# A change to a kernel

A Trainium2 kernel in Tile. Each change is traced through the code before it is run; then its result is given, and at the end why.

## The inputs

From the reference program:

~~~python
D_MODEL = 1024
BATCH = 1
SEQ = 2048
DEPTH = 1
HEAD_DIM = 64
ATT_WIDTH = D_MODEL // 2
N_ATT_HEADS = ATT_WIDTH // HEAD_DIM
DIL_PATTERNS = ((128, 1), (512, 4), (2048, 16))
POOL_WIDTH = D_MODEL - ATT_WIDTH
POOL_WINDOWS = (2, 4, 8, 16)
N_POOL_GROUPS = len(POOL_WINDOWS)
POOL_GROUP_DIM = POOL_WIDTH // N_POOL_GROUPS
IN_WIDTH = 3 * ATT_WIDTH + POOL_WIDTH
MIX_WIDTH = ATT_WIDTH + POOL_WIDTH
D_FF = ((8 * D_MODEL // 3 + 127) // 128) * 128
CONV_WIDTH = 3
PLE_DIM = 256
EPS = 1e-6
kernel_name = "hybrid_dilated_attn_multiscale_pool_block"
_drawn_inputs = setup_inputs
def setup_inputs(seed: int = 0) -> dict:
    key = jax.random.key(seed)
    ks = jax.random.split(key, 20)
    f32 = jnp.float32
    def nrm(k, shape, scale):
        return jax.random.normal(k, shape, f32) * scale
    return {
        "x": nrm(ks[0], (BATCH, SEQ, D_MODEL), 1.0),
        "p": nrm(ks[1], (DEPTH, BATCH, SEQ, PLE_DIM), 1.0),
        "ln_mix": 1.0 + nrm(ks[2], (DEPTH, D_MODEL), 0.02),
        "w_in": nrm(ks[3], (DEPTH, D_MODEL, IN_WIDTH), D_MODEL ** -0.5),
        "pool_w": nrm(ks[4], (DEPTH, N_POOL_GROUPS, POOL_GROUP_DIM, POOL_GROUP_DIM), POOL_GROUP_DIM ** -0.5),
        "pool_scale": 1.0 + nrm(ks[5], (DEPTH, POOL_WIDTH), 0.1),
        "w_out": nrm(ks[6], (DEPTH, MIX_WIDTH, D_MODEL), MIX_WIDTH ** -0.5),
        "ln_ffn": 1.0 + nrm(ks[7], (DEPTH, D_MODEL), 0.02),
        "w_up": nrm(ks[8], (DEPTH, D_MODEL, 2 * D_FF), D_MODEL ** -0.5),
        "conv_w": nrm(ks[9], (DEPTH, CONV_WIDTH, 2 * D_FF), CONV_WIDTH ** -0.5),
        "conv_b": nrm(ks[10], (DEPTH, 2 * D_FF), 0.02),
        "w_down": nrm(ks[11], (DEPTH, D_FF, D_MODEL), D_FF ** -0.5),
        "ln_ple": 1.0 + nrm(ks[12], (DEPTH, D_MODEL), 0.02),
        "w_ple_gate": nrm(ks[13], (DEPTH, D_MODEL, D_MODEL), D_MODEL ** -0.5),
        "w_ple": nrm(ks[14], (DEPTH, PLE_DIM, D_MODEL), PLE_DIM ** -0.5),
        "ln_final": 1.0 + nrm(ks[15], (D_MODEL,), 0.02),
    }
def setup_inputs(seed=0):
    import zlib
    import numpy as np
    out = dict(_drawn_inputs(seed))
    spreads = {}
    factors = {'ln_mix': 4.524, 'ln_ffn': 4.694, 'conv_b': 4.798, 'ln_ple': 8.0, 'ln_final': 2.861}
    for name, (base, spread) in spreads.items():
        noise = np.random.default_rng([zlib.crc32(name.encode()), seed]).standard_normal(out[name].shape)
        drawn = base * np.exp(spread * noise) if base else spread * noise
        out[name] = __import__('jax').numpy.asarray(drawn.astype(out[name].dtype))
    for name, factor in factors.items():
        out[name] = (out[name] * factor).astype(out[name].dtype)
    return out
~~~

## The kernel

This version passes the check below. Parts that the changes do not touch are left out, as marked.

~~~python
import math
from contextlib import ExitStack
import concourse.bass as bass
import concourse.tile as tile
from concourse import mybir
from concourse.masks import make_identity
from concourse._compat import with_exitstack
F32 = mybir.dt.float32
F32R = mybir.dt.float32r
AF = mybir.ActivationFunctionType
ALU = mybir.AluOpType
PSUM = bass.MemoryType.PSUM
DRAM = bass.MemoryType.DRAM
P = 128
D = 1024
KD = D // P
S = 2048
H = 8
DH = 64
NPAIR = H // 2
FF = 2816
NF = FF // P
CH = 512
NCH = S // CH
NQ = S // P
PLE = 256
KP = PLE // P
# ... lines 28 to 31 left out
V_MIX, V_FFN, V_PLE, V_FIN = 0, 8, 16, 24
# ... lines 33 to 38 left out
def fp(ap):
    return ap.bitcast(F32)
def rdma(nc, dst, src):
    nc.sync.dma_start(fp(dst) if dst.dtype == F32R else dst, fp(src) if src.dtype == F32R else src)
# ... lines 43 to 45 left out
    def later(self, n, fn):
        self.todo.append([n, fn])
    def tick(self):
        due = []
        for e in self.todo:
            e[0] -= 1
            if e[0] <= 0:
                due.append(e)
        for e in due:
            self.todo.remove(e)
            e[1]()
    def flush(self):
        while self.todo:
            self.tick()
def split(nc, hi, lo, src, low=None):
    nc.scalar.copy(hi, src)
    (low or nc.gpsimd).tensor_tensor(lo, src, fp(hi), op=ALU.subtract)
def mm3(nc, ps, wh, wl, ah, al, first, last):
    nc.tensor.matmul(ps, wh, ah, start=first, stop=False)
    nc.tensor.matmul(ps, wh, al, start=False, stop=False)
    nc.tensor.matmul(ps, wl, ah, start=False, stop=last)
def rms_scale(nc, g, st, acc, n=CH):
    nj = n // P
    for j in range(nj):
        nc.tensor.matmul(st[:, j : j + 1], acc[:, j * P : (j + 1) * P], g.ones, start=True, stop=True)
    ms = g.tiny.tile([P, 4], F32, tag="ms", bufs=2, name="ms")
    nc.scalar.activation(ms[:, :nj], st[:, :nj], AF.Identity, bias=g.eps, scale=1.0 / D)
    pw = g.tiny.tile([P, 4], F32, tag="pw", bufs=8, name="pw")
    nc.gpsimd.tensor_tensor(pw[:, :nj], ms[:, :nj], g.mhalf[:, :nj], op=ALU.pow)
    return pw
def spread_prep(nc, g, pool, pw, n=CH):
    nj = n // P
    ph = g.tiny.tile([P, 4], F32R, tag="ph", bufs=2, name="ph")
    pl = g.tiny.tile([P, 4], F32, tag="pl", bufs=2, name="pl")
    nc.vector.tensor_copy(ph[:, :nj], pw[:, :nj])
    nc.vector.tensor_tensor(pl[:, :nj], pw[:, :nj], fp(ph[:, :nj]), op=ALU.subtract)
    dgs = []
    for part in (fp(ph), pl):
        dg = g.f32r_tile(pool).rearrange("p (a b) -> p a b", a=4)
        nc.vector.tensor_tensor(
            dg[:, :nj],
            g.ident[:, None, :].to_broadcast([P, nj, P]),
            part[:, :nj, None].to_broadcast([P, nj, P]),
            op=ALU.mult,
        )
        dgs.append(dg)
    return dgs
def spread(nc, pool, g, bc, dgs, n=CH):
    nj = n // P
    for i, dg in enumerate(dgs):
        nc.tensor.matmul(bc[:, :n], g.onesr, dg[:, :nj].rearrange("p a b -> p (a b)"), start=i == 0, stop=i == 1)
    if pool is None:
        return bc
    inv = pool.tile([P, CH], F32, tag="inv", bufs=1, name="inv")
    nc.scalar.copy(inv[:, :n], bc[:, :n])
    return inv
def add_square(nc, pool, acc, src, first, nsq=1):
# ... lines 103 to 109 left out
def normed(nc, g, hi, lo, src, inv, col, eng=None):
    gain = g.vec[:, col : col + 1]
    (eng or nc.vector).tensor_tensor(src, src, inv, op=ALU.mult)
    nc.scalar.activation(hi, src, AF.Copy, scale=gain)
    nc.vector.scalar_tensor_tensor(lo, src, gain, fp(hi), op0=ALU.mult, op1=ALU.subtract)
def phase_project(tc, g, xT, w_in, pool_w, rcnt):
    nc = tc.nc
    tk = g.ticker
    NZ, NV = 6, 3
    chunks = [(0, 256), (256, 256)] + [(t, CH) for t in range(CH, S, CH)]
    with ExitStack() as ctx:
        wres = ctx.enter_context(tc.tile_pool(name="a_w", bufs=1, reuse_waits="tile"))
        sb = ctx.enter_context(tc.tile_pool(name="a_sb", bufs=1, reuse_waits="tile"))
        psum = ctx.enter_context(tc.tile_pool(name="a_ps", bufs=6, space=PSUM, reuse_waits="tile"))
        psum1 = ctx.enter_context(tc.tile_pool(name="a_ps1", bufs=1, space=PSUM, reuse_waits="tile"))
        def small(name):
            return sb.tile([P, CH], F32, tag="raw", bufs=3, name=name)
# ... lines 127 to 129 left out
        def load_w(pool, grp, k, tag, bufs, low=None):
            raw = small(f"wr{grp}_{k}")
            nc.sync.dma_start(raw, w_in[k * P : (k + 1) * P, grp * 512 : (grp + 1) * 512])
            hi = pool.tile([P, 512], F32R, tag=tag + "h", bufs=bufs, name=f"wh{grp}_{k}")
            lo = pool.tile([P, 512], F32R, tag=tag + "l", bufs=bufs, name=f"wl{grp}_{k}")
            split(nc, hi, lo, raw, low)
            return hi, lo
# ... lines 137 to 140 left out
        held = {}
        def squares(c):
            t0, n = chunks[c]
            st = Shared()
            st.n, st.xs = n, []
            st.acc = sb.tile([P, CH], F32, tag="acc", name="acc")
# ... lines 147 to 152 left out
        def scale(st):
            pw = rms_scale(nc, g, psum1.tile([P, CH], F32, tag="st", name="st"), st.acc, st.n)
            st.dgs = spread_prep(nc, g, sb, pw, st.n)
        def spread_(st):
            st.inv = spread(nc, None, g, psum1.tile([P, CH], F32, tag="st", name="bc"), st.dgs, st.n)
            st.hn = []
        def norm_k(st, k):
            hi = sb.tile([P, CH], F32R, tag="hnh", bufs=KD, name=f"hnh{k}")
            lo = sb.tile([P, CH], F32R, tag="hnl", bufs=KD, name=f"hnl{k}")
# ... lines 162 to 169 left out
        raw = small("pw_raw")
# ... lines 171 to 173 left out
        for c, (t0, n) in enumerate(chunks):
            cs = slice(t0, t0 + n)
            final = c == len(chunks) - 1
            nxt = None
            for gi, grp in enumerate((0, 1, 2, 3) if not final else (0, 1, 3, 2)):
# ... lines 179 to 183 left out
                nt = 4 if grp != 2 else n // P
                ps = [psum.tile([P, CH], F32, tag="b1", name=f"z{c}_{grp}_{j}") for j in range(nt)]
                for k in range(KD):
                    low = nc.vector if n < CH and k % 2 else nc.gpsimd
# ... lines 188 to 193 left out
                    ah, al = cur.hn[k]
                    for j in range(nt):
                        js = slice(j * P, (j + 1) * P)
# ... lines 197 to 203 left out
                for j in range(nt):
                    pj = ps[j][:, :n]
                    if grp == 0:
                        hi, lo = zt("qh")[:, :n], zt("ql")[:, :n]
# ... lines 208 to 211 left out
                    elif grp == 1:
                        hi, lo = zt("kh")[:, :n], zt("kl")[:, :n]
# ... lines 214 to 227 left out
def pool_branch(nc, g, sb, psum, c, q, ps, t0, n, tail, rc, pw_h, pw_l, zt, final):
    HALO = 15
    w = WINDOWS[q]
    cs = slice(t0, t0 + n)
# ... lines 232 to 259 left out
    def finish(dh, dlo):
        py = psum.tile([P, CH], F32, tag="py", name="py")[:, :n]
        mm3(nc, py, pw_h[:, q, :], pw_l[:, q, :], dh, dlo, True, True)
        sc = g.vec[:, V_PS + q : V_PS + q + 1]
        hi, lo = zt("mh")[:, :n], zt("ml")[:, :n]
        nc.scalar.activation(hi, py, AF.Copy, scale=sc)
        nc.vector.scalar_tensor_tensor(lo, py, sc, fp(hi), op0=ALU.mult, op1=ALU.subtract)
        nc.gpsimd.dma_start(fp(g.mh[4 + q][:, cs]), fp(hi))
        nc.gpsimd.dma_start(fp(g.ml[4 + q][:, cs]), fp(lo))
    if q == 0:
        means()
    else:
        g.ticker.later(2 * q, means)
def phase_attention(tc, g, mx, near_b, far_b):
    nc = tc.nc
    NS = H * NQ
    with ExitStack() as ctx:
        sb = ctx.enter_context(tc.tile_pool(name="b_sb", bufs=1, reuse_waits="tile"))
        ps_s = ctx.enter_context(tc.tile_pool(name="b_s", bufs=1, space=PSUM, reuse_waits="tile"))
        ps_t = ctx.enter_context(tc.tile_pool(name="b_t", bufs=2, space=PSUM, reuse_waits="tile"))
        ps_o = ctx.enter_context(tc.tile_pool(name="b_o", bufs=1, space=PSUM, reuse_waits="tile"))
        heads, steps, groups, pairs = {}, {}, {}, {}
        def load_qk(h):
            t = heads[h] = Shared()
            pr, e = h // 2, h % 2
            rows = slice(DH * e, DH * e + DH)
            t.qhh = sb.tile([P, S], F32R, tag="qhh", bufs=2, name=f"qhh{h}")
            t.qll = sb.tile([P, S], F32R, tag="qll", bufs=2, name=f"qll{h}")
            t.ks = sb.tile([P, S], F32R, tag="ks", bufs=2, name=f"ks{h}")
            t.nb = sb.tile([P, 640], F32, tag="nb", bufs=2, name=f"nb{h}")
            t.fb = sb.tile([P, P], F32, tag="fb", bufs=2, name=f"fb{h}")
            for half in range(2):
                hs = slice(half * DH, half * DH + DH)
                rdma(nc, t.qhh[hs], g.qh[pr][rows, :])
                rdma(nc, t.ks[hs], (g.kh if half == 0 else g.kl)[pr][rows, :])
                rdma(nc, t.qll[hs], g.ql[pr][rows, :])
            nc.sync.dma_start(t.fb, far_b[h])
# ... lines 297 to 299 left out
            t.kr = t.ks.rearrange("p (i r) -> p r i", r=16)
        def load_v(h):
# ... lines 302 to 306 left out
            for q in range(4):
                v1 = sb.tile([P, 4, P], F32R, tag="v1", bufs=7, name=f"v1_{h}_{q}")
                v3 = sb.tile([P, 4, P], F32R, tag="v3", bufs=6, name=f"v3_{h}_{q}")
                rdma(nc, v1, near_v[:, 4 * q : 4 * q + 4, h, :])
                rdma(nc, v3, far_v[:, 4 * q : 4 * q + 4, h, :])
                t.v1.append(v1)
                t.v3.append(v3)
        def scores(s):
            h, n = divmod(s, NQ)
            if s % (2 * NQ) == 0:
                pt = pairs[h // 2] = Shared()
                pt.st1 = mx.tile([P, 2, 2, NQ], F32, tag="st1", bufs=2, name="st1")
                pt.st3 = mx.tile([P, 2, 2, 16], F32, tag="st3", bufs=2, name="st3")
                pt.s1 = mx.tile([P, S], F32, tag="s1", bufs=2, name="s1")
                pt.s3 = mx.tile([P, 16, P], F32, tag="s3", bufs=2, name="s3")
            t, pt, e = heads[h], pairs[h // 2], h % 2
# ... lines 323 to 332 left out
            qs = slice(n * P, (n + 1) * P)
            for qq, first in ((t.qhh, True), (t.qll, False)):
                for dst, c0, cw in parts:
                    nc.tensor.matmul(dst, qq[:, qs], t.ks[:, c0 : c0 + cw], start=first, stop=not first, skip_group_check=True)
# ... lines 337 to 342 left out
            nm1 = pt.st1[:, 0, e, n : n + 1]
            nm3 = pt.st3[:, 0, e, n : n + 1]
# ... lines 345 to 347 left out
            nc.vector.tensor_tensor_reduce(tt[:, 640:], fv, t.fb, 1.0, BIG, ALU.add, ALU.min, nm3)
            ee = sb.tile([P, 768], F32, tag="ee", bufs=2, name="ee")
            nc.scalar.activation(
                ee[:, 640 - w : 640], tt[:, 640 - w : 640], AF.Exp, bias=nm1, scale=-1.0, accum_out=pt.st1[:, 1, e, n : n + 1]
            )
            nc.scalar.activation(
                ee[:, 640:], tt[:, 640:], AF.Exp, bias=nm3, scale=-1.0, accum_out=pt.st3[:, 1, e, n : n + 1]
            )
            st = steps[s] = Shared()
            st.ee, st.nb = ee, nb
        def turn(s):
            st = steps[s]
            st.tp = ps_t.tile([P, 1024], F32, tag="t", name="tp")
            for b in range(5 - st.nb, 6):
                bs = slice(b * P, (b + 1) * P)
                nc.tensor.transpose(st.tp[:, bs], st.ee[:, bs], g.ident)
        def high(s):
            if s % 4 == 0:
                gr = groups[s // 4] = Shared()
                gr.h = sb.tile([P, 24, P], F32R, tag="pth", bufs=2, name="pth")
                gr.l = sb.tile([P, 24, P], F32R, tag="ptl", bufs=2, name="ptl")
            gr, st = groups[s // 4], steps[s]
            m = s % 4
            b0, b1 = 6 * m + 5 - st.nb, 6 * m + 6
            st.src = st.tp[:, (5 - st.nb) * P : 6 * P]
            st.dh = gr.h[:, b0:b1, :].rearrange("p a b -> p (a b)")
            st.dl = gr.l[:, b0:b1, :].rearrange("p a b -> p (a b)")
            nc.scalar.copy(st.dh, st.src)
        def low(s):
            st = steps.pop(s)
            nc.vector.tensor_tensor(st.dl, st.src, fp(st.dh), op=ALU.subtract)
        def near_pv(gi, kbs):
            gr, t, q0 = groups[gi], heads[gi // 4], 4 * (gi % 4)
            for kb in kbs:
# ... lines 382 to 387 left out
                for pt in (gr.h, gr.l):
                    nc.tensor.matmul(
                        gr.o1[:, lo_m * P : (hi_m + 1) * P],
                        t.v1[kt // 4][:, kt % 4, :],
                        pt[:, b0 : b1 + 1 : 5, :],
                        start=(kb == 0 and pt is gr.h),
                        stop=(last and pt is gr.l),
                        skip_group_check=True,
                    )
        def far_pv(gi, ms):
            gr, t = groups[gi], heads[gi // 4]
            for m in ms:
                dst = gr.o3[:, m * P : (m + 1) * P]
                vv = t.v3[gi % 4][:, m, :]
                nc.tensor.matmul(dst, vv, gr.h[:, 6 * m + 5, :], start=True, stop=False, skip_group_check=True)
                nc.tensor.matmul(dst, vv, gr.l[:, 6 * m + 5, :], start=False, stop=True, skip_group_check=True)
        def halves_sum(dst, o, e, copy, tail):
            ev = sb.tile([P, CH], F32, tag="ev", bufs=3, name="ev")
            copy(ev, o)
            ot = sb.tile([P, CH], F32, tag="ot", bufs=2, name="ot")
            mine = slice(DH * e, DH * e + DH)
            other = slice(DH * (1 - e), DH * (1 - e) + DH)
            (nc.scalar if tail else nc.sync).dma_start(ot[mine], ev[other])
            nc.gpsimd.tensor_tensor(dst, ev[mine], ot[mine], op=ALU.add)
        def values(gi, part):
            gr = groups[gi]
            h, q = divmod(gi, 4)
            pt, e = pairs[h // 2], h % 2
            mine = slice(DH * e, DH * e + DH)
            if part == 0:
                gr.o1 = ps_o.tile([P, CH], F32, tag="o1", name="o1")
                near_pv(gi, (0, -4))
            elif part == 1:
                gr.o3 = ps_o.tile([P, CH], F32, tag="o3", name="o3")
                near_pv(gi, (-1, -3))
                far_pv(gi, (0,))
            elif part == 2:
                near_pv(gi, (-2, 1))
                far_pv(gi, (1,))
# ... lines 427 to 439 stand in the diff
            for s in range(NS + 10):
                if s < NS:
                    h, n = divmod(s, NQ)
                    if n == 3 and h + 1 < H:
                        load_qk(h + 1)
                    if n == 14 and h + 1 < H:
                        load_v(h + 1)
                    scores(s)
                if 0 <= s - 1 < NS:
                    turn(s - 1)
                v = s - 6
                if 0 <= v < NS:
                    values(v // 4, v % 4)
                if 0 <= s - 1 < NS:
                    high(s - 1)
                if 0 <= s - 2 < NS:
                    low(s - 2)
                v = s - 10
                if 0 <= v < NS and v % 4 == 0:
                    values_end(v // 4)
                for pr in range(NPAIR):
# ... lines 461 to 467 stand in the diff
                            mix_products(nc, g, mx, pr, pairs[pr], c)
                        if s == base + 15 + 5 * c:
                            mix_store(nc, g, mx, pr, pairs[pr], c)
    return pairs[NPAIR - 1]
def mix_stats(nc, g, sb, psum, pr, pt):
    tp = psum.tile([P, CH], F32, tag="o3", name="tps")
# ... lines 474 to 482 stand in the diff
def mix_weights(nc, g, sb, pr, pt):
    sn, st3 = pt.sn, pt.st3
    def sm(name):
        return sb.tile([P, 2, 16], F32, tag=name, name=name)
    lo = sm("lo")
    nc.vector.tensor_tensor(lo, sn[:, 0], st3[:, 0], op=ALU.min)
    wts = sb.tile([P, 2, 2, 16], F32, tag="wts", name="wts")
    ex = sb.tile([P, 2, 2, 16], F32, tag="ex", name="ex")
    nc.gpsimd.tensor_tensor(ex[:, 0], lo, sn[:, 0], op=ALU.subtract)
    nc.gpsimd.tensor_tensor(ex[:, 1], lo, st3[:, 0], op=ALU.subtract)
    nc.scalar.activation(wts, ex, AF.Exp)
    d1, d3 = sm("d1"), sm("d3")
    nc.gpsimd.tensor_tensor(d1, wts[:, 0], sn[:, 1], op=ALU.mult)
    nc.gpsimd.tensor_tensor(d3, wts[:, 1], st3[:, 1], op=ALU.mult)
    nc.gpsimd.tensor_tensor(d1, d1, d3, op=ALU.add)
    rs = sm("rs")
# ... lines 499 to 505 stand in the diff
    cs = slice(c * CH, (c + 1) * CH)
    eng = nc.gpsimd if pr < NPAIR - 1 else nc.vector
    wb = []
    for a in range(2):
        w = sb.tile([P, CH], F32, tag=f"wb{a}", bufs=1, name=f"wb{a}")
        nc.sync.dma_start(
            w, g.wd[pr][2 * a : 2 * a + 2, None, cs].to_broadcast([2, DH, CH])
        )
        wb.append(w)
    m1 = sb.tile([P, CH], F32, tag="m1", bufs=1, name="m1")
    m3 = sb.tile([P, CH], F32, tag="m3", bufs=1, name="m3")
    eng.tensor_tensor(m1, pt.s1[:, cs], wb[0], op=ALU.mult)
    eng.tensor_tensor(
        m3.rearrange("p (i r) -> p i r", r=16),
        pt.s3.rearrange("p r i -> p i r")[:, c * 32 : c * 32 + 32, :],
        wb[1].rearrange("p (i r) -> p i r", r=16),
        op=ALU.mult,
    )
    eng.tensor_tensor(m1, m1, m3, op=ALU.add)
    pt.m1 = m1
def mix_store(nc, g, sb, pr, pt, c):
    cs = slice(c * CH, (c + 1) * CH)
    eng = nc.gpsimd if pr < NPAIR - 1 else nc.vector
    hi = sb.tile([P, CH], F32R, tag="ah", bufs=1, name="ah")
# ... lines 530 to 541 stand in the diff
        psum = ctx.enter_context(tc.tile_pool(name="c_ps1", bufs=4, space=PSUM, reuse_waits="tile"))
        def bank(name):
            return psum.tile([P, CH], F32, tag="b1", name=name)
        def bank2(name):
            return ps2.tile([P, 1024], F32, tag="b2", name=name)
        def load_w(src, name, low=None):
            raw = sb.tile([P, 1024], F32, tag="raw", bufs=2, name="r" + name)
            nc.sync.dma_start(raw, src)
            hi = sb.tile([P, 1024], F32R, tag="wh", bufs=NW, name="h" + name)
            lo = sb.tile([P, 1024], F32R, tag="wl", bufs=NW, name="l" + name)
            split(nc, hi, lo, raw, low)
            return hi, lo
# ... lines 554 to 575 stand in the diff
            lo = hnp.tile([P, CH], F32R, tag="hnl", bufs=16, name=f"hnl{c}_{k}")
            return hi, lo
        def load_mix(c, k):
            cs = slice(c * CH, (c + 1) * CH)
            mh = cb.tile([P, CH], F32R, tag="mh", bufs=8, name=f"mh{c}_{k}")
            ml = cb.tile([P, CH], F32R, tag="ml", bufs=8, name=f"ml{c}_{k}")
            rdma(nc, mh, g.mh[k][:, cs])
            rdma(nc, ml, g.ml[k][:, cs])
# ... lines 584 to 599 stand in the diff
            mix = {k: load_mix(c, k) for k in ks[:split_at]}
            acc = new_acc()
            hs, xs = [], []
            pss = []
            def part(grp, kk):
                for k in kk:
                    for j in range(4):
                        js = slice((4 * grp + j) * P, (4 * grp + j + 1) * P)
                        mm3(nc, pss[grp][j], wo[k][0][:, js], wo[k][1][:, js], *mix[k], k == ks[0], k == ks[-1])
                    tk.tick()
            def begin(grp):
                if grp == 0:
                    pss.append([bank(f"o{c}_{j}") for j in range(4)])
                else:
                    two = [bank2(f"o{c}_{4 + 2 * j}") for j in range(2)]
                    pss.append([two[j // 2][:, (j % 2) * CH : (j % 2 + 1) * CH] for j in range(4)])
                for j in range(4):
                    x = cb.tile([P, CH], F32, tag="xh1", bufs=10, name=f"xc{c}")
                    nc.sync.dma_start(x, xT[4 * grp + j, :, cs])
                    xs.append(x)
            def end(grp):
                for j in range(4):
                    jj = 4 * grp + j
                    nc.vector.tensor_tensor(xs[jj], pss[grp][j], xs[jj], op=ALU.add)
                    nc.scalar.dma_start(g.h1[jj][:, cs], xs[jj])
                    add_square(nc, sb, acc, xs[jj], jj == 0)
                    hs.append(xs[jj])
            if c == 0:
                for grp in range(2):
                    begin(grp)
                    part(grp, ks[:7])
                for cc in range(NCH):
                    mix_products(nc, g, mx, NPAIR - 1, last_pair, cc)
                    mix_store(nc, g, mx, NPAIR - 1, last_pair, cc)
                mxs.close()
                hnp = ctx.enter_context(tc.tile_pool(name="c_hn", bufs=1, side="right", reuse_waits="tile"))
                mix[ks[7]] = load_mix(c, ks[7])
                for grp in range(2):
                    part(grp, ks[7:])
                    end(grp)
            else:
                for grp in range(2):
                    begin(grp)
# ... lines 643 to 653 stand in the diff
            for gi, fs in enumerate(groups):
                order += [("u", half, wh * NF + f) for f in fs for wh in range(2)]
                if gi > 0:
                    order += [("d", half, f) for f in groups[gi - 1]]
            order += [("d", half, f) for f in groups[-1]]
        order += [("g", 0, k) for k in range(NW)]
        units, nload = {}, [0]
        def ahead(n):
            while nload[0] < min(n, len(order)):
                kind, half, i = key = order[nload[0]]
                src = {"u": lambda: w_up[i], "d": lambda: rows(w_down, i), "g": lambda: rows(w_gate, i)}[kind]()
                units[key] = load_w(src, f"{kind}{half}_{i}")
                nload[0] += 1
# ... lines 667 to 675 stand in the diff
            nc.scalar.activation(dst, ps, AF.Identity, bias=cb_, scale=cw[2])
# ... lines 677 to 685 stand in the diff
            pss = [bank2(f"up{half}_{f}_{w}") for w in range(2)]
            ws = [None, None]
            turns = [(w, c) for c in range(2) for w in range(2)] if first else [(w, c) for w in range(2) for c in range(2)]
            ys = []
            for w, c in turns:
                if ws[w] is None:
                    ws[w] = unit("u", half, w * NF + f)
                wh, wl = ws[w]
                for k in range(KD):
                    ksl = slice(k * P, (k + 1) * P)
                    mm3(nc, pss[w][:, c * CH : (c + 1) * CH], wh[:, ksl], wl[:, ksl], *hn2[2 * half + c, k], k == 0, k == KD - 1)
                tk.tick()
                if c == 1:
                    y = fb.tile([P, 1024], F32, tag="y", bufs=3, name="y")
                    conv(y, pss[w], w * NF + f, half)
# ... lines 701 to 708 stand in the diff
            wd = [unit("d", half, f) for f in fs]
            for c in range(2):
                for j in range(KD):
                    js = slice(j * P, (j + 1) * P)
                    ps = bank("dn")
                    for i in range(len(fs)):
                        a = [z[:, c * CH : (c + 1) * CH] for z in acts[i]]
                        mm3(nc, ps, wd[i][0][:, js], wd[i][1][:, js], *a, i == 0, i == len(fs) - 1)
                    nc.vector.tensor_tensor(hs[c][j], hs[c][j], ps, op=ALU.add)
                    if done:
# ... lines 719 to 726 stand in the diff
                tmp = fb.tile([P, CH], F32, tag="nt", bufs=2, name="nt")
                nc.scalar.dma_start(tmp, src[k][:, cs])
                normed(nc, g, *hn2[key, k], tmp, inv, col + k, nc.gpsimd)
        def chunk(c):
            return slice(c * CH, (c + 1) * CH)
        for half in range(2):
# ... lines 733 to 787 stand in the diff
            for k in range(KP):
                raw = db.tile([P, CH], F32, tag="nt", bufs=3, name="praw")
                nc.sync.dma_start(raw, pT[k, :, cs])
                hi = db.tile([P, CH], F32R, tag="pph", bufs=2, name="pph")
                lo = db.tile([P, CH], F32R, tag="ppl", bufs=2, name="ppl")
                split(nc, hi, lo, raw)
# ... lines 794 to 822 stand in the diff
                    nc.vector.scalar_tensor_tensor(hs[j], hs[j], gain, inv, op0=ALU.mult, op1=ALU.mult)
                    nc.scalar.dma_start(outT[j, :, cs], hs[j])
            tk.later(1, one)
        tk.flush()
@with_exitstack
def tile_layer(ctx, tc, xT, pT, vec, w_in, pool_w, w_out, w_up, w_down, w_gate, w_ple, near_b, far_b, rcnt, outT, upto=9):
    nc = tc.nc
    g = Shared()
    cst = ctx.enter_context(tc.tile_pool(name="cst", bufs=1))
    dr = ctx.enter_context(tc.tile_pool(name="dr", bufs=1, space=DRAM))
    g.ident = cst.tile([P, P], F32, tag="ident", name="ident")
    make_identity(nc, g.ident)
    g.ones = cst.tile([P, 1], F32, tag="ones", name="ones")
    nc.gpsimd.memset(g.ones, 1.0)
    g.onesr = cst.tile([P, P], F32R, tag="onesr", name="onesr")
    nc.vector.tensor_copy(g.onesr, g.ones.to_broadcast([P, P]))
    g.tiny = ctx.enter_context(tc.tile_pool(name="tiny", bufs=1))
    g.pw = {}
# ... lines 841 to 848 left out
    g.qh = per(NPAIR, [P, S], F32R, "qh")
    g.ql = per(NPAIR, [P, S], F32R, "ql")
    g.kh = per(NPAIR, [P, S], F32R, "kh")
    g.kl = per(NPAIR, [P, S], F32R, "kl")
    g.vs = dr.tile([NQ, P, H, 2, DH], F32R, tag="vs", name="vs")
    g.mh = per(KD, [P, S], F32R, "mh")
    g.ml = per(KD, [P, S], F32R, "ml")
    g.std = per(NPAIR, [64, P], F32, "std")
    g.wd = per(NPAIR, [4, S], F32, "wd")
    g.h1 = per(KD, [P, S], F32, "h1")
    g.h2 = per(KD, [P, S], F32, "h2")
    g.ticker = Ticker()
    with tc.manual_schedule(engines={mybir.EngineType.PE}):
        phase_project(tc, g, xT, w_in, pool_w, rcnt)
        if upto > 1:
            mxs = ExitStack()
            mx = mxs.enter_context(tc.tile_pool(name="b_mx", bufs=1, side="right", reuse_waits="tile"))
            last = phase_attention(tc, g, mx, near_b, far_b)
            if upto > 2:
                phase_rest(tc, g, mxs, mx, last, xT, pT, w_out, w_up, w_down, w_gate, w_ple, outT)
            else:
                mxs.close()
    return g
_INS = ["xT", "pT", "vec", "w_in", "pool_w", "w_out", "w_up", "w_down", "w_gate", "w_ple", "near_b", "far_b", "rcnt"]
def _layout(i):
# ... lines 874 to 882 left out
    one = (dn >= 0) & (dn <= 128)
    two = (dn >= 0) & (dn <= 512) & (dn % 4 == 0)
    df = 16 * (qi - np.arange(P)[None])
    for h in range(H):
        sl = 2.0 ** (-8.0 * (h + 1) / H)
        b = sl * dn - np.where(one & two, math.log(2.0), 0.0)
        near[h] = np.where(one | two, b, BIG).astype(f)
# ... lines 890 to 892 left out
    return {
        "xT": c(np.asarray(i["x"])[0].T).reshape(KD, P, S),
        "pT": c(np.asarray(i["p"])[0, 0].T).reshape(KP, P, S),
# ... lines 896 to 902 left out
        "w_out": c(np.asarray(i["w_out"])[0]),
        "w_up": c(np.asarray(i["w_up"])[0].reshape(KD, P, 2 * NF, P).transpose(2, 1, 0, 3).reshape(2 * NF, P, D)),
        "w_down": c(np.asarray(i["w_down"])[0]),
        "w_gate": c(np.asarray(i["w_ple_gate"])[0]),
# ... lines 907 to 911 left out
def kernel(**inputs):
# ... lines 913 to 918 left out
    for name in _INS:
        a = laid[name]
        arrays[f"in_{name}_dram"] = a
        args.append(nc.dram_tensor(f"in_{name}_dram", a.shape, mybir.dt.from_np(a.dtype), kind="ExternalInput").ap())
    out = nc.dram_tensor("out_0_dram", (KD, P, S), F32, kind="ExternalOutput").ap()
# ... lines 924 to 927 left out
~~~

## The check

Each version is built for the chip and then run in the instruction-level simulator with its race detector on. The run must end, and the outputs must be finite and agree with the reference within bounds. A version can fail by a data race, a semaphore race, a deadlock, NaN or inf, wrong values, a read of memory that it has not written, or a refusal by the build. The simulator fills memory that was never written with NaN and refuses most reads of bytes that still belong to an earlier tile. Tile gives a tile its slot at its first write; tiles of one tag take their slots in the order in which the code first writes them, while other ready work may be reordered; a deadlock over slots is found when the kernel is built.

## Change 1, to the kernel above

~~~diff
--- before.py
+++ after.py
@@ -427,13 +427,13 @@
             else:
                 near_pv(gi, (2, 3))
                 far_pv(gi, (2, 3))
-                halves_sum(pt.s1[mine, q * CH : (q + 1) * CH], gr.o1, e, nc.scalar.copy, gi >= 30)
+                halves_sum(pt.s1[mine, q * CH : (q + 1) * CH], gr.o1, e, nc.scalar.copy, gi >= 29)
         def values_end(gi):
             gr = groups.pop(gi)
             h, q = divmod(gi, 4)
             pt, e = pairs[h // 2], h % 2
             mine = slice(DH * e, DH * e + DH)
-            halves_sum(pt.s3[mine, 4 * q : 4 * q + 4, :].rearrange("p r i -> p (r i)"), gr.o3, e, nc.vector.tensor_copy, gi >= 30)
+            halves_sum(pt.s3[mine, 4 * q : 4 * q + 4, :].rearrange("p r i -> p (r i)"), gr.o3, e, nc.vector.tensor_copy, gi >= 29)
         with tc.manual_schedule(engines={mybir.EngineType.PE, mybir.EngineType.DVE, mybir.EngineType.Activation}):
             load_qk(0)
             load_v(0)
@@ -461,7 +461,7 @@
                     base = (pr + 1) * 2 * NQ
                     if s == base + 2:
                         mix_stats(nc, g, mx, ps_o, pr, pairs[pr])
-                    if s == base + 8:
+                    if s == base + 8 and pr < NPAIR - 1:
                         mix_weights(nc, g, mx, pr, pairs[pr])
                     for c in range(NCH):
                         if s == base + 11 + 5 * c:
@@ -474,9 +474,10 @@
     nc.tensor.transpose(tp[:64, :P], pt.st1.rearrange("p a e n -> p (a e n)"), g.ident)
     sx = sb.tile([64, P], F32, tag="sx", name="sx")
     nc.vector.tensor_copy(sx, tp[:64, :P])
-    nc.sync.dma_start(g.std[pr], sx)
+    q = nc.sync if pr < NPAIR - 1 else nc.gpsimd
+    q.dma_start(g.std[pr], sx)
     pt.sn = sb.tile([P, 2, 2, 16], F32, tag="sn", name="sn")
-    nc.sync.dma_start(
+    q.dma_start(
         pt.sn.rearrange("p a e r -> p (a e) r"),
         g.std[pr].rearrange("(ae n) q -> ae (n q)", n=NQ).rearrange("ae (i r) -> i ae r", r=16),
     )
@@ -499,7 +500,7 @@
     nc.vector.reciprocal(rs, d1)
     for a in range(2):
         nc.gpsimd.tensor_tensor(wts[:, a], wts[:, a], rs, op=ALU.mult)
-    nc.sync.dma_start(
+    (nc.sync if pr < NPAIR - 1 else nc.gpsimd).dma_start(
         g.wd[pr].rearrange("ae (i r) -> i ae r", r=16), wts.rearrange("p a e r -> p (a e) r")
     )
 def mix_products(nc, g, sb, pr, pt, c):
@@ -530,12 +531,13 @@
     lo = sb.tile([P, CH], F32R, tag="al", bufs=1, name="al")
     nc.vector.tensor_copy(hi, pt.m1)
     eng.tensor_tensor(lo, pt.m1, fp(hi), op=ALU.subtract)
-    rdma(nc, g.mh[pr][:, cs], hi)
-    rdma(nc, g.ml[pr][:, cs], lo)
+    q = nc.gpsimd if pr == NPAIR - 2 and c == NCH - 1 else nc.sync
+    q.dma_start(fp(g.mh[pr][:, cs]), fp(hi))
+    q.dma_start(fp(g.ml[pr][:, cs]), fp(lo))
 def phase_rest(tc, g, mxs, mx, last_pair, xT, pT, w_out, w_up, w_down, w_gate, w_ple, outT):
     nc = tc.nc
     tk = g.ticker
-    NW = 6
+    NW = 5
     with ExitStack() as ctx:
         sb = ctx.enter_context(tc.tile_pool(name="c_sb", bufs=1, reuse_waits="tile"))
         ps2 = ctx.enter_context(tc.tile_pool(name="c_ps2", bufs=2, space=PSUM, reuse_waits="tile"))
@@ -554,22 +556,26 @@
         def load_w2(pool, src, name, low=None):
             raw = sb.tile([P, 1024], F32, tag="raw", bufs=2, name="r" + name)
             nc.sync.dma_start(raw, src)
-            hi = pool.tile([P, 1024], F32R, tag="xh", bufs=2, name="h" + name)
-            lo = pool.tile([P, 1024], F32R, tag="xl", bufs=2, name="l" + name)
+            hi = pool.tile([P, 1024], F32R, tag="xh", bufs=3, name="h" + name)
+            lo = pool.tile([P, 1024], F32R, tag="xl", bufs=3, name="l" + name)
             split(nc, hi, lo, raw, low)
             return hi, lo
         g.f32r_tile = lambda pool: pool.tile([P, CH], F32R, tag="dg", bufs=2, name="dg")
         def new_acc():
             return sb.tile([P, CH], F32, tag="acc", bufs=2, name="acc")
         hn2 = {}
+        stat = [bank2]
         rows = lambda w, k: w[k * P : (k + 1) * P, :]
         cctx = ExitStack()
         cb = cctx.enter_context(tc.tile_pool(name="c_c", bufs=1, reuse_waits="tile"))
         ks = [4, 5, 6, 7, 0, 1, 2, 3]
         wo = {}
-        for i, k in enumerate(ks):
-            low = nc.vector if i % 2 else nc.gpsimd
-            wo[k] = load_w(rows(w_out, k), f"wo{k}", low) if i < NW else load_w2(cb, rows(w_out, k), f"wo{k}", low)
+        with tc.manual_schedule(engines={mybir.EngineType.DVE, mybir.EngineType.Activation}):
+            for i, k in enumerate(ks):
+                if i == 4:
+                    mix_weights(nc, g, mx, NPAIR - 1, last_pair)
+                low = nc.vector
+                wo[k] = load_w(rows(w_out, k), f"wo{k}", low) if i < NW else load_w2(cb, rows(w_out, k), f"wo{k}", low)
         hnp = None
         def hn_tiles(c, k):
             hi = hnp.tile([P, CH], F32R, tag="hnh", bufs=16, name=f"hnh{c}_{k}")
@@ -584,16 +590,16 @@
             return mh, ml
         def out_norm(c, acc, hs):
             def one():
-                g.pw[c] = rms_scale(nc, g, bank2("st"), acc)
+                g.pw[c] = rms_scale(nc, g, stat[0]("st"), acc)
                 if c < 2:
                     dgs = spread_prep(nc, g, sb, g.pw[c])
-                    tk.later(3, lambda: two(dgs))
+                    tk.later(2, lambda: two(dgs))
             def two(dgs):
                 inv = spread(nc, sb, g, bank2("bc"), dgs)
                 for k in range(KD):
                     hn2[c, k] = hn_tiles(c, k)
                     normed(nc, g, *hn2[c, k], hs[k], inv, V_FFN + k)
-            tk.later(2, one)
+            tk.later(4, one)
         for c in range(NCH):
             cs = slice(c * CH, (c + 1) * CH)
             split_at = 7 if c == 0 else 8
@@ -643,11 +649,10 @@
                     part(grp, ks)
                     end(grp)
             out_norm(c, acc, hs)
-        tk.flush()
         cctx.close()
+        stat[0] = bank
         fctx = ExitStack()
         fb = fctx.enter_context(tc.tile_pool(name="c_f", bufs=1, reuse_waits="tile"))
-        halo = fb.tile([P, 2 * NF, 2], F32, tag="halo", name="halo")
         order = []
         groups = [(f, f + 1) for f in range(0, NF, 2)]
         for half in range(2):
@@ -667,9 +672,12 @@
         used = [0]
         def unit(*key):
             used[0] += 1
-            ahead(used[0] + 3)
+            ahead(used[0] + 2)
             return units.pop(key)
+        halo = []
         def conv(dst, ps, f, half):
+            if not halo:
+                halo.append(fb.tile([P, 2 * NF, 2], F32, tag="halo", name="halo"))
             cw = [g.vec[:, V_CW + 2 * NF * i + f : V_CW + 2 * NF * i + f + 1] for i in range(3)]
             cb_ = g.vec[:, V_CB + f : V_CB + f + 1]
             W = 1024
@@ -677,9 +685,9 @@
             nc.vector.scalar_tensor_tensor(dst[:, 1:], ps[:, : W - 1], cw[1], dst[:, 1:], op0=ALU.mult, op1=ALU.add)
             nc.vector.scalar_tensor_tensor(dst[:, 2:], ps[:, : W - 2], cw[0], dst[:, 2:], op0=ALU.mult, op1=ALU.add)
             if half == 0:
-                nc.vector.tensor_copy(halo[:, f, :], ps[:, W - 2 : W])
+                nc.vector.tensor_copy(halo[0][:, f, :], ps[:, W - 2 : W])
             else:
-                hl = halo[:, f, :]
+                hl = halo[0][:, f, :]
                 nc.vector.scalar_tensor_tensor(dst[:, 0:1], hl[:, 1:2], cw[1], dst[:, 0:1], op0=ALU.mult, op1=ALU.add)
                 nc.vector.scalar_tensor_tensor(dst[:, 0:2], hl, cw[0], dst[:, 0:2], op0=ALU.mult, op1=ALU.add)
         def up(f, half, first):
@@ -701,8 +709,8 @@
                     ys.append(y)
             nc.scalar.activation(ys[0], ys[0], AF.Silu)
             nc.vector.tensor_tensor(ys[0], ys[0], ys[1], op=ALU.mult)
-            ah = fb.tile([P, 1024], F32R, tag="ah", bufs=3, name="ah")
-            al = fb.tile([P, 1024], F32R, tag="al", bufs=3, name="al")
+            ah = fb.tile([P, 1024], F32R, tag="ah", bufs=4, name="ah")
+            al = fb.tile([P, 1024], F32R, tag="al", bufs=4, name="al")
             split(nc, ah, al, ys[0])
             return ah, al
         def down(fs, acts, hs, half, done=None):
@@ -719,8 +727,7 @@
                         done(c, j)
                     if j % 4 == 3:
                         tk.tick()
-        def renorm(pw, src, cs, key, col, n=CH):
-            dgs = spread_prep(nc, g, sb, pw, n)
+        def renorm(dgs, src, cs, key, col, n=CH):
             inv = spread(nc, sb, g, bank("bc"), dgs, n)
             for k in range(KD):
                 hn2[key, k] = hn_tiles(key, k)
@@ -733,55 +740,62 @@
             hs = [[], []]
             prev = None
             for gi, fs in enumerate(groups):
-                acts = [up(f, half, gi == 0 and f == 0) for f in fs]
+                final = gi == len(groups) - 1
+                acts = [up(fs[0], half, gi == 0)]
+                if final:
+                    dgs = spread_prep(nc, g, sb, g.pw[2 if half == 0 else 4])
+                acts.append(up(fs[1], half, False))
                 if gi == 0:
                     for c in range(2):
                         for j in range(KD):
                             ht = fb.tile([P, CH], F32, tag="h", bufs=16, name=f"h{half}_{c}_{j}")
                             nc.sync.dma_start(ht, g.h1[j][:, chunk(2 * half + c)])
                             hs[c].append(ht)
-                if gi == len(groups) - 1:
+                if final:
                     if half == 0:
-                        for c in range(2, 4):
-                            renorm(g.pw[c], g.h1, chunk(c), c, V_FFN)
+                        renorm(dgs, g.h1, chunk(2), 2, V_FFN)
                     else:
-                        renorm(g.pw[4], g.h2, chunk(0), 4, V_PLE)
+                        renorm(dgs, g.h2, chunk(0), 4, V_PLE)
                 if prev is not None:
                     down(*prev, hs, half)
                 prev = (fs, acts)
+            if half == 0:
+                renorm(spread_prep(nc, g, sb, g.pw[3]), g.h1, chunk(3), 3, V_FFN)
             accs = [new_acc(), new_acc()]
             def done(c, j):
                 add_square(nc, sb, accs[c], hs[c][j], j == 0)
                 nc.scalar.dma_start(g.h2[j][:, chunk(2 * half + c)], hs[c][j])
                 if j == KD - 1:
                     def fin(row=4 + 2 * half + c, acc=accs[c]):
-                        g.pw[row] = rms_scale(nc, g, bank("st"), acc)
-                    tk.later(1, fin)
+                        g.pw[row] = rms_scale(nc, g, stat[0]("st"), acc)
+                    tk.later(3, fin)
             down(*prev, hs, half, done)
-        tk.flush()
         fctx.close()
+        stat[0] = bank2
         db = ctx.enter_context(tc.tile_pool(name="c_d", bufs=1, reuse_waits="tile"))
         ahead(len(order))
         wg = [units.pop(("g", 0, k)) for k in range(NW)]
-        wg += [load_w2(db, rows(w_gate, k), f"wg{k}") for k in range(NW, KD)]
+        wg += [load_w2(db, rows(w_gate, k), f"wg{k}", nc.vector if k % 2 else None) for k in range(NW, KD)]
         wp = []
         for k in range(KP):
             raw = sb.tile([P, 1024], F32, tag="raw", bufs=2, name="rwp")
             nc.sync.dma_start(raw, rows(w_ple, k))
             hi = db.tile([P, 1024], F32R, tag="wph", bufs=2, name="wph")
             lo = db.tile([P, 1024], F32R, tag="wpl", bufs=2, name="wpl")
-            split(nc, hi, lo, raw)
+            split(nc, hi, lo, raw, nc.vector if k % 2 else None)
             wp.append((hi, lo))
         pieces = [(0, CH, 0, 4), (CH, CH, 0, 5), (2 * CH, CH, 0, 6), (3 * CH, CH, 0, 7)]
         def norm3(i):
             t0, n, off, row = pieces[i]
             dgs = spread_prep(nc, g, sb, g.pw[row])
-            inv = spread(nc, sb, g, bank2("bc"), dgs)
-            for k in range(KD):
-                hn2[row, k] = hn_tiles(row, k)
-                tmp = db.tile([P, CH], F32, tag="nt", bufs=3, name="nt")
-                nc.sync.dma_start(tmp, g.h2[k][:, t0 : t0 + n])
-                normed(nc, g, *hn2[row, k], tmp, inv, V_PLE + k)
+            def rest():
+                inv = spread(nc, sb, g, bank2("bc"), dgs)
+                for k in range(KD):
+                    hn2[row, k] = hn_tiles(row, k)
+                    tmp = db.tile([P, CH], F32, tag="nt", bufs=3, name="nt")
+                    nc.sync.dma_start(tmp, g.h2[k][:, t0 : t0 + n])
+                    normed(nc, g, *hn2[row, k], tmp, inv, V_PLE + k)
+            tk.later(2, rest)
         for i, (t0, n, off, row) in enumerate(pieces):
             cs = slice(t0, t0 + n)
             pp = []
@@ -794,29 +808,53 @@
                 pp.append((hi, lo))
             acc = new_acc()
             hs = []
-            for j in range(KD):
+            def gate(k, j, gp):
                 js = slice(j * P, (j + 1) * P)
+                mm3(nc, gp, wg[k][0][:, js], wg[k][1][:, js], *hn2[row, k], k == 0, k == KD - 1)
+            def embed(j, pl):
+                js = slice(j * P, (j + 1) * P)
+                for k in range(KP):
+                    mm3(nc, pl, wp[k][0][:, js], wp[k][1][:, js], *pp[k], k == 0, k == KP - 1)
+            def close(j, gp, pl):
                 ht = db.tile([P, CH], F32, tag="h3", bufs=11, name="h3")
                 nc.sync.dma_start(ht, g.h2[j][:, cs])
                 hs.append(ht)
-                gp = bank("gp")
-                for k in range(KD):
-                    mm3(nc, gp, wg[k][0][:, js], wg[k][1][:, js], *hn2[row, k], k == 0, k == KD - 1)
-                pl = bank("pl")
-                for k in range(KP):
-                    mm3(nc, pl, wp[k][0][:, js], wp[k][1][:, js], *pp[k], k == 0, k == KP - 1)
-                tk.tick()
                 sg = db.tile([P, CH], F32, tag="sg", bufs=2, name="sg")
                 nc.scalar.activation(sg, gp, AF.Sigmoid)
                 nc.vector.tensor_tensor(sg, sg, pl, op=ALU.mult)
                 nc.vector.tensor_tensor(ht, ht, sg, op=ALU.add)
                 add_square(nc, sb, acc, ht, j == 0)
-                if j == 1 and i + 1 < len(pieces):
-                    norm3(i + 1)
+            if i == 0:
+                for grp in range(2):
+                    gps = [bank("gp") for _ in range(4)]
+                    for k in range(KD):
+                        for j in range(4):
+                            gate(k, 4 * grp + j, gps[j])
+                        if k % 2:
+                            tk.tick()
+                    two = [bank2("pl") for _ in range(2)]
+                    pls = [two[j // 2][:, (j % 2) * CH : (j % 2 + 1) * CH] for j in range(4)]
+                    for j in range(4):
+                        embed(4 * grp + j, pls[j])
+                    for j in range(4):
+                        close(4 * grp + j, gps[j], pls[j])
+                    if grp == 0:
+                        norm3(i + 1)
+            else:
+                for j in range(KD):
+                    gp = bank("gp")
+                    for k in range(KD):
+                        gate(k, j, gp)
+                    pl = bank("pl")
+                    embed(j, pl)
+                    tk.tick()
+                    close(j, gp, pl)
+                    if j == 2 and i + 1 < len(pieces):
+                        norm3(i + 1)
             def one(acc=acc, hs=hs, cs=cs):
                 dgs = spread_prep(nc, g, sb, rms_scale(nc, g, bank2("st"), acc))
-                tk.later(1, lambda: two(dgs, hs, cs))
-            def two(dgs, hs, cs):
+                tk.later(1, lambda: two_(dgs, hs, cs))
+            def two_(dgs, hs, cs):
                 inv = spread(nc, sb, g, bank2("bc"), dgs)
                 for j in range(KD):
                     gain = g.vec[:, V_FIN + j : V_FIN + j + 1]
~~~

### Trace

1. Hunks in diff order.
- `halves_sum`: the scalar-queue switch moves from `gi >= 30` to `gi >= 29`.
- `mix_weights` for pair 3 leaves the attention loop. The `std`/`sn`/`wd` DMAs of pair 3 go to gpsimd, and so does pair 2's last `mix_store`.
- `NW` 6→5; tags `xh`/`xl` 2→3.
- The `wo` loads, with `mix_weights` at `i == 4`, run under a DVE/Activation manual schedule.
- `out_norm` delays are 4 and 2; `stat[0]` picks the stats bank.
- Both mid-phase flushes are removed; `halo` becomes lazy; `ahead(used[0] + 2)`; `ah`/`al` 3→4.
- `renorm` takes ready `dgs`, and chunk 3 is renormed after the loop. `fin` delay is 3.
- Final phase: `gate`/`embed`/`close`, with piece 0 grouped k-outer; `norm3` split by `later(2, rest)`.

2. At gi=29, part 3 runs at s = 6+119 = 125 and `values_end` at s = 126. The Activation-issued `ot` DMA waits for `copy(ev, o)`, traced just before it. The `ot` slot (2) waits for older gpsimd adds, also earlier in the code. No wait points forward.

3. Is pair 3's `mix_weights` run exactly once, with its inputs? base = 128. `mix_stats` runs at s=130, inside the loop's last s=137, and writes `pt.sn`. The old call at 136 is skipped; the new one passes `last_pair`, which is `pairs[NPAIR - 1]`. `mx` stays open until `mxs.close()`, after the four `mix_products`. The first reader of `g.wd[3]` is there, later than the gpsimd write. `std` and `wd` are DRAM tiles, so their write-to-read edges are tracked and do not rest on queue order. Between two DMAs the Trainium skill's DMA page demands a completion wait, and Tile emits it.

4. Are the gpsimd DMAs legal? All are F32 to F32: `sx` to `std`, `std` to `sn`, `wts` to `wd`, and `fp(hi)` to `fp(g.mh...)`. None casts, none touches PSUM. `sn` has 128×4 runs of 16 elements, a small descriptor count. SBUF partitions come from dim 0.

5. Manual block. DVE order: four splits, `mix_weights` min, reciprocal, then four splits. The min waits for `sn`, issued earlier on gpsimd. Activation's Exp waits for gpsimd subtracts, which need only the min. `raw` (2) frees in code order, and the block issues no printed PE instruction. Nothing there closes a ring.

6. Weight slots. `wo`: i=0..4 take five `wh`/`wl` slots and i=5,6,7 take three `xh`/`xl`. Gate: k=0..4 from `units`, k=5,6,7 from `load_w2`. `order` also uses `range(NW)`, so `units.pop(("g",0,4))` exists. At call n, load n+2 takes the slot of item n-3. First: n=1 loads items 1..3, displacing `wo` tiles already finished. Middle: in a down, both `wd` items n-1 and n are live, and n-3 is an earlier weight (an up weight, or in a half's last down a weight of the down before) with no later PE use. Last: the remaining g items replace used items. Five slots suffice.

7. Space: one [P,1024] F32 slot is 4096 bytes. `wh`+`wl` lose 8192. `cb` and `db` each gain 8192 through `xh`/`xl`; `fb` gains 8192 through `ah`/`al`. Those three are not open together, so each phase nets to zero bytes. The total cannot be formed with the left-out tiles, but it does not grow. PSUM stays 2×2 + 4 = 8 banks.

8. `out_norm` timing: each `part(grp, ks)` ticks 8 times. For chunk 1, `one` fires at tick 4 of chunk 2's group 0 and `two` at tick 6. Could `xh1` (10) lock? Chunk 2's third and fourth x loads wait for chunk 1's `hs[0]`, `hs[1]`, read by `normed` after tick 6. PE up to tick 6 needs only `mix`, loaded before those DMAs, and the slots are needed only by `end(0)`, after tick 8. It is freed in time. The stats and bc `bank2` tiles come before `begin(1)` takes both; the released ones from chunk 1's `end(1)` serve them.

9. Removed flush before `cctx.close()`: what is pending? Only chunk 3's `one` with count 4. It reads `acc` (pool `sb`) and skips `two` because c is not below 2. It fires at the fourth tick of the first `up`, with `stat[0] = bank`, when both `bank2` slots may be held by `up`. `pw[3]` thus exists long before its prep. That waiting callback holds nothing from `cb`.

10. `fin` counts. Half 0, c=0: added at j=7, ticks at that j, at c=1 j=3 and at j=7, so row 4 fires. Row 5 has two left and fires at the second tick of half 1's first `up`. Row 4 is read at half 1's final group and row 5 in piece 0. Half 1: row 6 fires likewise; row 7 has two left over `fctx.close()`, fires at piece 0 k=3 with `bank2`, and its first reader is `norm3(3)` in piece 2. `acc` is in `sb`, so closing `fb` is harmless. `pw` (8): indices 5..8, 9..12, 13..16 after the projection's five; index 13 replaces 5, already consumed.

11. Does `dg` (2) ever hold two preps? Final group: prep, `up(fs[1])`, spread; ticks there call only rms. The `pw[3]` prep follows the first spread. Piece 0: prep after group 0, `rest` at group 1's k=3, then piece 0's `one` at piece 1 j=0, `two_` at j=1, `norm3` at j=2 and `rest` at j=4. Pieces never overlap two preps.

12. `hn` slots (16): row 2 replaces 0 after the last half-0 `up`, row 3 replaces 1 before half 1. Row 4 replaces 2, row 5 replaces 3 in piece 0, row 6 replaces 4 in piece 1 and row 7 replaces 5 in piece 2. Each displaced set has no later reader. `h3` (11): piece 1's close(0..2) take slots 9..11; close(3) needs a release, and `two_` was traced at j=1.

13. Piece 0: four `gp` banks, each with its own start at k=0 and stop at k=7. Then two `pl` pairs, halves at 512 columns, one bank each, so no group's start clears another's bits. Group 1's gates wait for group 0's Sigmoids, traced earlier; the bc `bank2` waits for the DVE products, also earlier. `sg` (2) alternates Activation and DVE without a ring. DVE takes one PSUM input, `pl`. The closures bind properly: `rest` takes its own `row`, and `gate` is called at once.

14. Lazy `halo`: created in the first conv and written for f before half 1 reads the same f; all 44 rows are covered. `ah`/`al` (4) cover two previous plus two current acts.

15. Weighing: no fault found. The riskiest access is row 7's stats after the removed flush; `stat[0] = bank2`, the `sb`-held `acc`, and its firing in piece 0 before `norm3(3)` close it. The other exposed place, slot waits of `xh1` against the later `two`, is closed by tick 6 preceding `end(0)`. Some doubt remains over left-out lines and the nested manual schedule. The forecast is a pass.

Verdict before the run: it passes the check (chance of passing: 81 in 100).

### Result

The version passed the check.

## Why change 1 passed

A near version deadlocked:

~~~text
DeadlockException: Deadlock detected!
Tile st_18776 (needed by I-18777, InstMatmult from kernel.py::70) is waiting for a slot of tag 'b1' of pool 'c_ps1' (bufs=4); all of that tag's slots are held by gp_18724, gp_18725, gp_18726, gp_18727.
Tile nt_18981 (needed by I-18982, InstDMACopy from kernel.py::789) is waiting for a slot of tag 'nt' (without tag= or offset=, a tile's tag is its name) of pool 'c_d' (bufs=3); all of that tag's slots are held by nt_18960, nt_18967, nt_18974.
[cut]
~~~

From that version to this one (the hunks that bear on the fault; 5 others are left out):

~~~diff
--- before.py
+++ after.py
@@ -564,4 +565,5 @@
             return sb.tile([P, CH], F32, tag="acc", bufs=2, name="acc")
         hn2 = {}
+        stat = [bank2]
         rows = lambda w, k: w[k * P : (k + 1) * P, :]
         cctx = ExitStack()
@@ -762,8 +768,9 @@
                 if j == KD - 1:
                     def fin(row=4 + 2 * half + c, acc=accs[c]):
-                        g.pw[row] = rms_scale(nc, g, bank("st"), acc)
+                        g.pw[row] = rms_scale(nc, g, stat[0]("st"), acc)
                     tk.later(3, fin)
             down(*prev, hs, half, done)
         fctx.close()
+        stat[0] = bank2
         db = ctx.enter_context(tc.tile_pool(name="c_d", bufs=1, reuse_waits="tile"))
         ahead(len(order))
~~~

The tightest place is piece 0 of the last phase. `gps = [bank("gp") for _ in range(4)]` takes all four `b1` slots of `c_ps1`, and the PE needs them until the gate at k=7. The `fin` of row 7 is still pending: `tk.later(3, fin)` is counted down once by the tick at j=7, then by the ticks at k=1 and k=3, so its `rms_scale` matmul is issued in PE program order before gate k=4. `stat[0] = bank2` after `fctx.close()` gives that `st` a slot of tag `b2`, where the last `up` tiles are free once their conv is done and `pl` comes later.

The near version hard-codes `bank("st")` in `fin`. Its message shows exactly this: `st_18776` waits for tag `b1`, held by `gp_18724` to `gp_18727`. Those slots cannot be released until gates that stand behind the waiting matmul on the manually scheduled PE. The `nt_18981` line is likely downstream: `normed` waits for an `inv` whose spread stands behind the same matmul. The deciding rule comes from the code and the message: a tile on an in-order engine must not need a slot whose release stands later on that engine.

The trace in hindsight. Step 10 decided it, with step 15: row 7's `fin` "fires at piece 0 k=3 with `bank2`", and 3 minus the tick at j=7 leaves two, so k=1 and k=3 recount correctly. Step 13 counted the four `gp` banks but did not join them to that callback. One detail is false: step 11, "ticks there call only rms". In the final group's `up(fs[1])` nothing is pending, since the c=3 `one` and row 5's `fin` fired in the first `up` of their halves; the true number of callbacks is zero, and its conclusion on `dg` stands. The pass settles the doubts about left-out lines and the nested manual schedule for this build and the simulator only; a chip run was not run.

To carry over. When a flush is removed and deferred callbacks cross into a phase that holds every slot of a PSUM tag across ticks, count the ticks to each callback's firing and check that its tile comes from a tag whose release stands earlier on the in-order PE.
